# A change to a kernel

A Trainium2 kernel in raw Bass. Each change is traced through the code before it is run; then its result is given, and at the end why.

## The inputs

From the reference program:

~~~python
D_MODEL = 1024
BATCH = 1
SEQ = 256
DEPTH = 2
N_MIXERS = 2
N_SB_LAYERS = (DEPTH + 1) // 2
N_MLA_LAYERS = DEPTH // 2
Q_BLOCK = 128
EPS = 1e-6
SB_HEADS = 16
SB_HEAD_DIM = D_MODEL // SB_HEADS
MLA_HEADS = 16
MLA_Q_LORA = 256
MLA_KV_LORA = 128
MLA_NOPE_DIM = 64
MLA_ROPE_DIM = 32
MLA_V_DIM = 64
ROPE_THETA = 10000.0
D_FF = 2816
FFN_RESIDUAL_WEIGHT = 0.5
N_NORMS_PER_LAYER = 6
N_A_LAYERS = DEPTH // 2
N_B_LAYERS = DEPTH - N_A_LAYERS
PLE_DIM = 256
NORM_EPS = 1e-6
GATED_NORM_EPS = 1e-5
SSM_EXPAND = 2
D_INNER = SSM_EXPAND * D_MODEL
SSM_HEADDIM = 64
SSM_HEADS = D_INNER // SSM_HEADDIM
SSM_GROUPS = 8
SSM_HPG = SSM_HEADS // SSM_GROUPS
SSM_STATE = 128
CONV_K = 4
CONV_DIM = D_INNER + 2 * SSM_GROUPS * SSM_STATE
D_IN_PROJ = D_INNER + CONV_DIM + SSM_HEADS
SSD_CHUNK = 128
HEAD_DIM = 64
N_Q_HEADS = D_MODEL // HEAD_DIM
N_KV_HEADS = 2
Q_PER_KV = N_Q_HEADS // N_KV_HEADS
WINDOW = 128
ROT_DIM = HEAD_DIM // 4
ROPE_THETA_2 = 500000.0
PEER_HEADS = 8
N_KEYS = 128
def setup_inputs(seed=0):
    out = dict(first_inputs(seed))
    for name, value in second_inputs(seed + 1).items():
        if name != "x":
            out[name + "_2"] = value
    return out
def setup_inputs(seed=0):
    import zlib
    import numpy as np
    out = dict(_drawn_inputs(seed))
    spreads = {}
    factors = {'ssm_conv_b_2': 3.175,
     'ssm_D_2': 2.99,
     'kv_norm_2': 5.363,
     'kv_b_2': 5.688,
     'attn_norm_2': 8.0,
     'q_b_2': 8.0,
     'sinks_2': 8.0,
     'o_b_2': 15.421,
     'ple_norm_2': 6.93}
    for name, (base, spread) in spreads.items():
        noise = np.random.default_rng([zlib.crc32(name.encode()), seed]).standard_normal(out[name].shape)
        drawn = base * np.exp(spread * noise) if base else spread * noise
        out[name] = __import__('jax').numpy.asarray(drawn.astype(out[name].dtype))
    for name, factor in factors.items():
        out[name] = (out[name] * factor).astype(out[name].dtype)
    return out
~~~

## The kernel

This version passes the check below. Parts that the changes do not touch are left out, as marked.

~~~python
import concourse.bass as bass
from concourse import mybir
from contextlib import ExitStack
import numpy as np
F32 = mybir.dt.float32
F32R = mybir.dt.float32r
U32 = mybir.dt.uint32
I32 = mybir.dt.int32
ACT = mybir.ActivationFunctionType
ALU = mybir.AluOpType
AX = mybir.AxisListType
P = 128
D = 1024
# ... lines 14 to 28 left out
KEYS = 128
TOPK = 16
PH = 8
# ... lines 32 to 44 left out
def first_blocks():
    at, n = {}, 0
    for name, count in PARTS:
        at[name] = n
        n += count
    at["end"] = n
    return at
AT = first_blocks()
SLOTS = 4
FIRST_PART = {"ffn0": "ffn0", "sb": "sb_qkv", "ffn1": "ffn1", "ffn2": "ffn2", "mla": "mla_in", "ffn3": "ffn3",
# ... lines 55 to 59 left out
POOL_BLOCKS = {"sb": [24 + 8], "mla": [4 + 3, 2 + 8], "ssm": [], "peer0": [SUBS],
# ... lines 61 to 63 left out
LATE_BY_DVE = {AT[part] + k for part, ks in (("sb_out", (5, 7)), ("ple0_gate", (5, 7)), ("ple1_gate", (5, 7)),
                                             ("mla_in", (2, 3)), ("mla_uq", (2,))) for k in ks}
SECONDS = {AT[part] + 1 for part in FIRST_PART.values()}
TAIL = 4
# ... lines 68 to 82 left out
OWN_COLS = [("neg_strict", 3 * P), ("lo_incl", P), ("neg_causal", 3 * P), ("neg_window", 3 * P), ("kv_b", 256), ("neg_after", P), ("dt_bias", SH), ("a_log", SH), ("d_skip", SH),
            ("pT0", 2 * T), ("pT1", 2 * T), ("subkeys0", 2 * KEYS), ("subkeys1", 2 * KEYS)]
OWN_OF = {"sb": ("neg_strict", 4 * P), "mla": ("neg_causal", 3 * P), "swa": ("neg_window", 3 * P + 256),
          "ssm": ("neg_after", P + 3 * SH), "ple0": ("pT0", 2 * T), "ple1": ("pT1", 2 * T),
          "peer0": ("subkeys0", 2 * KEYS), "peer1": ("subkeys1", 2 * KEYS)}
def col_offsets():
    at, n = {}, 0
    for name, width in COLS:
        at[name] = (n, width)
        n += width
    at["end"] = (n, 0)
    for name, width in OWN_COLS:
        at[name] = (n, width)
        n += width
    return at
CAT = col_offsets()
NCOLS = CAT["end"][0]
ROWS = 11
EXPERT = 2 * D
UNITS = TB * PH
GROUP = 4
EVEN = [(k, k + GROUP) for k in range(0, TOPK, GROUP)]
FINE = [(k, k + 2) for k in range(0, TOPK - 2, 2)] + [(14, 15), (15, 16)]
FRONT = 4
# ... lines 107 to 115 stand in the diff
EARLY_GATE = {(PH + 6, 2): 0, (PH + 6, 3): 1, (PH + 7, 0): 2, (PH + 7, 1): 3}
BEFORE = {"ffn0": -1, "sb": 0, "ffn1": 1, "ffn2": 2, "mla": 3, "ffn3": 4, "ssm": 5, "peer0": 6, "ple0": 7, "kv": 8,
          "peer1": 9, "ple1": 10}
NORM_ROWS = ["ffn0", "sb", "ffn1", "ffn2", "ffn3"]
TURNED_APART = ["ffn1", "ffn2", "ffn3"]
AFTER_NORMED = ["sb", "ffn1", "ffn2", "mla", "ffn3"]
NORM_OF = {"ffn0": 0, "sb": 1, "ffn1": 2, "ffn2": 3, "mla": 4, "ffn3": 5, "ssm": 6, "peer0": 7, "ple0": 8,
           "kv": 9, "swa": 10, "peer1": 11, "ple1": 12}
def build_program(nc, stream, experts, x_in, pos_in, cols_in, rows_in, out):
    n_blocks = AT["end"]
    ctx = ExitStack()
    with ctx:
        def sb(name, shape, dt=F32):
            return ctx.enter_context(nc.sbuf_tensor(name, shape, dt))
        def sem(name):
            return ctx.enter_context(nc.semaphore(name))
        def placed():
            return -(-nc.sbuf_base // 32) * 32
        def plain(name, at, *dims):
            return nc.alloc_sbuf_tensor_at(name, [P, *dims], F32, offset=at)
        x = sb("x", [P, TB, D])
        hT_at = placed()
        hT = sb("hT", [P, 2, KD, T], F32R)
        hT_hi, hT_lo = hT[:, 0], hT[:, 1]
        ring = sb("ring", [P, RING, BLK])
# ... lines 141 to 150 left out
        arena = sb("arena", [P, SPACE])
# ... lines 152 to 170 left out
        def region(at, *dims):
            n = 1
            for d in dims:
                n *= d
            return split(arena[:, at:at + n], *dims), at + n
        in_arena = {}
        def rounded(name, at, *dims):
# ... lines 178 to 184 left out
            return in_arena[name, at][(slice(None),) * (1 + len(dims))], at + n
# ... lines 186 to 205 left out
        expert_landed = [sem(f"expert_landed{i}") for i in range(HELD)]
        xn, _ = region(0, TB, D)
        ang, _ = region(SPACE - 8 * D, 4, TB, 24)
        ARENA = TB * D
        S = {}
# ... lines 211 to 217 left out
        def sb_regions():
            return places(ARENA, ("own", (4, P)), ("oT", (2, KD, T)), ("v", (TB, D)), ("q", (2, T)),
                          ("k", (2, T)), ("az", (2, 384)), ("ez", (2, 384)), ("lz", (2, 384)), ("sp", (2, 384)),
                          ("z", (2, 2, 384)), ("t", (2, 384)), ("a", (2, 384)))
        def places(at, *wanted, limit=SPACE):
            r = {}
            for name, dims in wanted:
                r[name], at = rounded(name, at, *dims) if name in ROUNDED else region(at, *dims)
# ... lines 226 to 229 left out
        def ple_regions():
            return rounded("pT", ARENA + 2 * T, 2, 2, T)[0], region(ARENA + 6 * T, TB, D)[0]
        def attention_regions(a):
            own = ([("mp", (TB, MLA_IN)), ("cn", (TB, QL + KVL)), ("cT", (2, 3, T)), ("q", (TB, HEADS * QD)),
                    ("k", (TB, HEADS * QD)), ("v", (TB, HEADS * 64)), ("qkT", (2, 2, 512))] if a == 0 else
                   [("kv_b", (256,)), ("kv", (TB, 256)), ("kd", (TB, 2, P)), ("kT", (2, T)), ("q", (TB, D)), ("qT", (2, T)),
                    ("nsink", (HEADS,)), ("es", (2, 4))])
            return places(ARENA, ("own", (3 * P,)), *own, ("st", (2, 2, 384)), ("p", (2, 2, 384)), ("pT", (2, 384)), ("nm", (2, 4)),
                          ("su", (2, 4)), ("rc", (4,)), ("oT", (2, KD, T)), ("rot", (4, HEADS * 16)))
        def ssm_regions():
            r = places(ARENA, ("own", (P,)), ("dt_bias", (SH,)), ("a_log", (SH,)), ("d_skip", (SH,)),
                       ("later", (6 * P,)), ("zs", (TB, DI)), ("bc", (SG, 2, T)), ("tile", (4, T)), ("xs", (TB, DI)),
                       ("L", (SG, 2, HPG, P)), ("Bl", (SG, P)), ("X", (2, TB, T)), ("Xd", (2, T)), ("a2", (2, 64)),
                       ("st", (2, T)), ("t", (2, TB, T)), ("inter", (T,)), ("acc", (4, T)), ("u", (64,)), ("az", (64,)),
                       ("ez", (64,)), ("lz", (64,)), ("dt", (64,)), ("a", (64,)), ("acs", (64,)), ("nacs", (64,)),
                       ("de", (64,)), ("dte", (64,)), ("eacs", (64,)), ("eA", (SH,)), ("dtd", (SH,)))
            at = ARENA + P + 3 * SH + 6 * P + TB * DI + SG * 2 * T + 4 * T + TB * DI
            r["yT"] = rounded("yT", at, SG, 2, 2, T)[0]
            r["ta2"] = rounded("ta2", at - TB * DI, 2, 2, HPG, P)[0]
            return r
        def peer_regions():
            r = places(ARENA, ("own", (2 * KEYS,)), ("s", (TB, SUBS, KEYS)), ("s2", (2, KEYS)), ("sv", (2, TOPK)),
                       ("si", (2, TOPK)), ("cand", (256,)), ("cand2", (256,)), ("bs", (TOPK,)),
                       ("bp", (TOPK,)), ("pa", (2, TOPK)), ("pf", (2, TOPK)), ("eq", (2, TOPK, TOPK)),
                       ("pk", (2, TOPK)), ("at", (TOPK,)), ("idx", (2, TOPK)), ("e", (2, TOPK)), ("sum", (1,)),
# ... lines 255 to 260 stand in the diff
            return r
        second_projected = row[:, 0, :]
        def ple_xT(k, b):
            return ps[:, 4 + 2 * b + k // 4, (k % 4) * P:(k % 4 + 1) * P]
        def ple_gate_bank(b):
            return 4 - 2 * b
        block = ctx.enter_context(nc.Block())
        queries_in_w, queries_in_ring_hi = plain("queries_in_w", w_at, 2, BLK), plain("queries_in_ring_hi", ring_hi_at, SLOTS, BLK)
        low_of_h = plain("queries_in_h_lo", hT_at + 4 * KD * T, 2, BLK)
        h_for_queries = plain("h_for_queries", hT_at, KD, T)
        def raw(b):
            l, m = QUERY.get(b, (0, SLOTS))
            if m < 2:
                return region(0, 2, BLK)[0][:, m, :]
            if m < SLOTS:
                return peer_regions()["s"][:, m - 2, SUBS // 2:SUBS, :].rearrange("p m c -> p (m c)")
            if m < 2 * SLOTS:
                return ring[:, b % RING, :]
            if m < 2 * SLOTS + 2:
                return low_of_h[:, m - 2 * SLOTS, :]
            if m < 3 * SLOTS:
                return queries_in_w[:, m - 2 * SLOTS - 2, :]
            return queries_in_ring_hi[:, b % SLOTS, :]
        def turns_before(b):
            return b // RING - sum((b >= AT[f"peer{l}_q"] + SLOTS) + 2 * (b >= AT[f"peer{l}_q"] + SUBS) for l in range(2))
# ... lines 286 to 299 left out
        def part(b):
            if b in LAST_GATES:
                hi_lo = rounded("gate_parts", HELD_AT + LAST_GATES[b] % HELD * EXPERT, 2, BLK)[0]
# ... lines 303 to 327 left out
        lows_by = {v: n - KD * sum(v > NORM_OF[f"peer{l}"] for l in range(2)) for v, n in hT_by.items()}
# ... lines 329 to 332 left out
            def link(ins):
                n[0] += 1
                ins.then_inc(chain, 1)
                engine.wait_ge(chain, n[0])
            return link
        HALF = D // 2
        PIECES = ((0, slice(0, D)), (1, slice(0, HALF)), (1, slice(HALF, D)))
# ... lines 340 to 342 left out
        def wait_y(e, n, piece):
            if piece < 2:
                e.wait_ge(y_ready, 2 * n + piece + 1)
            elif LAYERS[n].startswith("peer"):
                e.wait_ge(of("expert_free"), PICKS * (int(LAYERS[n][-1]) + 1))
# ... lines 348 to 360 left out
        def late(n):
# ... lines 362 to 384 left out
        def own_before(name):
            return sum(n in OWN_OF for n in LAYERS[:LAYERS.index(name)])
        @block.sync
        def _(sp):
            sp.dma_start(x[:, :, :], x_in.rearrange("(b p) d -> p b d", p=P)).then_inc(x_loaded, 16)
            sp.dma_start(cols[:, :], cols_in[:, 0:NCOLS]).then_inc(cols_loaded, 16)
            sp.dma_start(pos[:, :], pos_in).then_inc(pos_loaded, 16)
            for j in range(RING):
                sp.dma_start(ring[:, j, :], stream[j]).then_inc(loaded[j], 16)
            b = RING
            while b < n_blocks:
                if b in OUTS:
                    first_query = AT[f"peer{OUTS[b]}_q"]
                    if OUTS[b] == 0:
                        sp.wait_ge(used, AT["ssm_z"])
                    else:
                        sp.wait_ge(of("swa_kv"), 1)
                    for m in (0, 1, 2 * SLOTS + 2, 2 * SLOTS + 3):
                        sp.dma_start(raw(first_query + m), stream[first_query + m]).then_inc(raw_loaded(first_query + m), 16)
                if b in QUERY:
                    l, m = QUERY[b]
                    if m == 0:
                        sp.wait_ge(used, AT["swa_out" if l else "ssm_out"])
                        for early in (2 * SLOTS, 2 * SLOTS + 1):
                            sp.dma_start(raw(b + early), stream[b + early]).then_inc(raw_loaded(b + early), 16)
                        if l == 0:
                            sp.wait_ge(of("ssm_yT_d"), 2 * SG)
                        else:
                            sp.wait_ge(of("att_o"), HEADS)
                        for early in (2, 3):
                            sp.dma_start(raw(b + early), stream[b + early]).then_inc(raw_loaded(b + early), 16)
                    if m < SLOTS or m // SLOTS == 2:
                        b += 1
                        continue
                    if m < 2 * SLOTS:
                        who, own = SPLIT[b - 2 * SLOTS][1:]
                        sp.wait_ge(lo_ready[who], own + 1)
                    else:
                        sp.wait_ge(used, AT[f"peer{l}_q"] - SLOTS + m % SLOTS + 1)
                    sp.dma_start(raw(b), stream[b]).then_inc(raw_loaded(b), 16)
                    b += 1
                    continue
                if b in NEXT_IN_RING:
                    sp.wait_ge(used, NEXT_IN_RING[b] + 1)
                    sp.dma_start(raw(b), stream[b]).then_inc(raw_loaded(b), 16)
                    b += 1
                    continue
                way = SPLIT.get(b - RING, (0, "used"))[1]
                end = b
                while end < n_blocks and end not in QUERY and (end == b or end not in OUTS) and SPLIT.get(end - RING, (0, "used"))[1] == way and (end == b or end not in HELD_BACK):
# ... lines 435 to 441 stand in the diff
                if turns < 2:
                    turns = 0
                else:
                    with sp.Fori(0, turns) as i:
                        for j in range(RING):
                            sp.wait_ge(free, i * RING + (first + j))
                            sp.dma_start(ring[:, (b + j) % RING, :], stream[bass.ds(i * RING + (b + j), 1)]
                                         .rearrange("a p n -> (a p) n")).then_inc(loaded[(b + j) % RING], 16)
                for j in range(turns * RING, end - b):
                    sp.wait_ge(free, first + j)
                    sp.dma_start(ring[:, (b + j) % RING, :], stream[b + j]).then_inc(loaded[(b + j) % RING], 16)
                b = end
            for n, (b, c) in enumerate((b, slice(h * HALF, (h + 1) * HALF)) for b in range(TB) for h in range(2)):
                sp.wait_ge(of("result"), n + 1)
                sp.dma_start(out[b * P:(b + 1) * P, c], xn[:, b, c]).then_inc(out_done, 16)
            sp.wait_ge(out_done, 16 * 2 * TB)
        @block.tensor
        def _(pe):
            ident = col("ident")
            pe.wait_ge(cols_loaded, 16)
            def turned(out, b, k):
                return pe.transpose(out, x[:, b, k * P:(k + 1) * P], ident)
            def normed_and_turned(out, b, k):
                return pe.matmul(out, x[:, b, k * P:(k + 1) * P], inverse_rms(b), start=True, stop=True)
# ... lines 466 to 490 left out
            def first_queries(l):
                base = AT[f"peer{l}_q"]
                both = region(0, 2, BLK)[0]
                for m in range(2):
                    wait_loaded(pe, base + m)
                for k in range(KD):
                    if k % 2 == 0:
                        pe.wait_ge(of("peer_hT0_a"), KD * l + k + 2)
                    last = pe.matmul(ps[:, 0, 0:T], parts_for_queries(k, slice(0, P)), both[:, :, k * P:(k + 1) * P],
# ... lines 500 to 507 left out
            def first_key_scores(l):
                R = peer_regions()
                subkeys = split(own_columns(f"peer{l}"), 2, KEYS)
# ... lines 511 to 547 left out
            def split_column_block(b, dst, i=None, per_turn=0, entering=None):
                wait_split(pe, b, i, per_turn)
                for k in range(KD):
                    if entering is not None:
                        wait_hT(entering, k)
                    c = slice(k * P, (k + 1) * P)
# ... lines 554 to 556 left out
            def split_column_pair(b, bank_at, i=None, per_turn=0, entering=None):
                wait_split(pe, b, i, per_turn)
                for k in range(KD):
                    if entering is not None:
                        wait_hT(entering, k)
                    hi, lo = ring_parts(b, slice(k * P, (k + 1) * P))
# ... lines 563 to 565 left out
            def h_tiles(k, b):
                t = slice(b * P, (b + 1) * P)
# ... lines 568 to 571 left out
            def by_rows(dst, tile, b, half, start, stop):
                return products(dst, tile, ring_parts(b, slice(half * 512, half * 512 + 512)), start, stop)
# ... lines 574 to 585 left out
            def last_row_blocks(first, n, tiles, wait=None, banks=0, beside=None):
                ks = range(max(n - TAIL, 0), n)
                for b, half in ((0, None), (1, 0), (1, 1)):
                    for k in ks:
# ... lines 590 to 599 left out
                        if half is not None and beside is not None:
                            beside(half, k - ks[0])
# ... lines 602 to 613 left out
            def w_tiles(k, b):
                t = slice(b * P, (b + 1) * P)
# ... lines 616 to 651 left out
            def stick_breaking():
# ... lines 653 to 662 left out
                def scores(j):
# ... lines 664 to 669 left out
                    for e in range(2):
                        z, h = ps[:, 2 * (j % 2) + e, :], slice(64 * e, 64 * e + 64)
# ... lines 672 to 674 left out
                def sums(j):
# ... lines 676 to 678 left out
                    for e in range(2):
                        r, sp_ = ps[:, 4 + e, :], R["sp"][:, e]
# ... lines 681 to 683 left out
                def values(j):
# ... lines 685 to 687 left out
                    for e in range(2):
                        o, a_ = ps[64 * e:64 * e + 64, 7, :], R["a"][:, e]
                        c = slice((2 * j + e) * 64, (2 * j + e) * 64 + 64)
# ... lines 691 to 694 left out
                def out_of_first(ks):
                    for k in ks:
# ... lines 697 to 700 left out
                def out_of_second(ks):
                    for k in ks:
# ... lines 703 to 722 left out
            def mla():
# ... lines 724 to 726 left out
                def latent_block(m, tb):
# ... lines 728 to 730 left out
                    for k in (2 * m, 2 * m + 1):
                        if tb == 0:
                            wait_hT(NORM_OF["mla"], k)
                        last = products(ps[:, tb, 0:MLA_IN], h_tiles(k, tb),
                                        ring_parts(b, slice((k % 2) * MLA_IN, (k % 2 + 1) * MLA_IN)),
# ... lines 736 to 752 left out
                for tb in range(TB):
                    pe.wait_ge(of("mla_cTs"), tb + 1)
                    pe.wait_ge(of("mla_cTl"), tb + 1)
                    for n in range(3):
# ... lines 757 to 763 left out
                        for k in range(2):
                            last = products(ps[:, 4 * tb + n, :], c_tiles(k, tb),
                                            ring_parts(b, slice(k * 512, (k + 1) * 512)), k == 0, k == 1)
# ... lines 767 to 770 left out
                for tb in range(TB):
                    pe.wait_ge(of(("mla_q_a", "mla_q_d")[tb]), 1)
                    for n in range(2):
# ... lines 774 to 776 left out
                        for half in range(2):
                            last = products(ps[:, 4 * tb + 2 * n + half, :], c_tiles(2, tb),
                                            ring_parts(b, slice(half * 512, (half + 1) * 512)), True, True)
# ... lines 780 to 787 left out
            def swa():
# ... lines 789 to 791 left out
                for k in range(KD):
# ... lines 793 to 796 left out
                    for tb in range(TB):
                        last = products(ps[:, 2 + tb, 0:256], h_tiles(k, tb),
                                        ring_parts(b, slice((k % 4) * 256, (k % 4 + 1) * 256)),
# ... lines 800 to 813 left out
            def head_pairs(a, R):
# ... lines 815 to 827 left out
                def scores(j):
# ... lines 829 to 831 left out
                    for e in range(2):
                        h = slice(64 * e, 64 * e + 64)
# ... lines 834 to 901 left out
            def ssm():
# ... lines 903 to 906 left out
                for k in range(KD):
                    wait_hT(NORM_OF["ssm"], k)
                    last = products(ps[0:SH, 3, 0:T], ring_parts(b, slice(k * SH, (k + 1) * SH)),
# ... lines 910 to 921 left out
                def sums(n):
                    into = ps[:, decay_in(n), :]
# ... lines 924 to 926 left out
                    for part in range(2):
                        pe.matmul(into, R["later"][:, 5 * P:6 * P], R["ta2"][:, n % 2, part].rearrange("p a b -> p (a b)"),
                                  start=part == 0, stop=False)
                    pe.matmul(into, R["later"][:, 0:P], R["later"][:, P:5 * P], start=False, stop=True)\
# ... lines 931 to 1011 left out
                def y_tiles(k, b):
                    t = slice(b * P, (b + 1) * P)
# ... lines 1014 to 1045 left out
            def peer(l):
# ... lines 1047 to 1049 left out
                subkeys = split(own_columns(f"peer{l}"), 2, KEYS)
# ... lines 1051 to 1053 left out
                def query_second(m):
                    if m == 0:
                        pe.wait_ge(of("peer_s0_read"), l + 1)
                    for k in range(KD):
                        if m == 0 and k % 2 == 0:
                            pe.wait_ge(hT_a, hT_by[v] + k + 2)
                        last = block_product(m, k, slice(P, T))
# ... lines 1061 to 1065 left out
                def query(m):
# ... lines 1067 to 1069 left out
                    for k in range(KD):
                        last = block_product(m, k, slice(0, T))
# ... lines 1072 to 1081 left out
                def values(n, group):
                    tb = n // PH
                    pe.wait_ge(of("peer_diag"), group_count(l, n, group) + 1)
                    for k in range(*groups_of(n)[group]):
                        first, end = n % PH == 0 and k == 0, n % PH == PH - 1 and k == TOPK - 1
                        v = R["held"][:, (PICKS * l + TOPK * n + k) % HELD, D:]
                        diag = R["diag"][:, k % (2 * GROUP), :]
                        lower = pe.matmul(ps[:, 2 * tb, :], diag, v[:, 0:HALF], start=first, stop=end)
                        if tb == 1 and (first or end):
                            lower.then_inc(y_ready, 1)
                        pe.matmul(ps[:, 2 * tb + 1, :], diag, v[:, HALF:D], start=first, stop=end)\
# ... lines 1093 to 1182 left out
        def _(act):
# ... lines 1184 to 1189 left out
            def squares(parts, into=arena):
                at = 0
                for n, (src, w) in enumerate(parts):
                    junk = into[:, at:at + w]
# ... lines 1194 to 1197 left out
            def square(src, into, stat, done=None, weight=1.0):
                last = act.activation(into, src, ACT.Square, scale=1.0 / (32.0 * weight), accum_out=ss[:, stat:stat + 1])
# ... lines 1200 to 1223 left out
            def statistics(n, weight=None):
# ... lines 1225 to 1229 left out
                if late(n):
# ... lines 1231 to 1244 left out
            def first_high_parts(n):
# ... lines 1246 to 1250 left out
                for k in range(KD):
                    if k % 2 == 0:
                        act.wait_ge(of("peer_xT0"), 4 * l + k // 2 + 1)
                    act.activation(parts_for_queries(k, slice(0, P)), in_xT(k)[:, 0:P], ACT.Copy, scale=gain(v, k))\
# ... lines 1255 to 1266 left out
            def norm_in(name):
# ... lines 1268 to 1272 left out
                into = attention_regions(1)["oT"][:, 0] if name == "swa" else hT_hi
                for k in range(KD):
# ... lines 1275 to 1279 left out
                    act.activation(into[:, k, :], in_xT(k, name), ACT.Copy, scale=gain(v, k)).then_inc(hT_a, 1)
# ... lines 1281 to 1292 left out
            def ffn(f, name):
# ... lines 1294 to 1297 left out
                hid = region(ARENA, 4, 2, T)[0]
# ... lines 1299 to 1361 left out
            def attention(a, R):
# ... lines 1363 to 1374 left out
                def exps(j):
# ... lines 1376 to 1378 left out
                    for e in range(2):
                        for tb in range(TB):
                            c = slice(0, P) if tb == 0 else slice(P, 3 * P)
# ... lines 1382 to 1474 left out
            def ssm():
# ... lines 1476 to 1526 left out
                def silu(j):
                    act.wait_ge(of("conv_taps"), 3 * j + 3)
                    if j < BC_TILES:
                        into = R["bc"][:, j // 2, j % 2, :]
                    else:
                        into = R["tile"][:, j % 4, :]
                        if j >= BC_TILES + 4:
                            act.wait_ge(of("ssm_xT"), (j - BC_TILES - 4) // 2 + 1)
                    act.activation(into, R["acc"][:, j % 4, :], ACT.Silu).then_inc(of("conv_done"), 1)
# ... lines 1536 to 1587 left out
            def peer(l):
# ... lines 1589 to 1592 left out
                def second_high_parts():
                    v = NORM_OF[f"peer{l}"]
                    for k in range(KD):
                        if k % 2 == 0:
                            act.wait_ge(xT_ready, KD * norms_before(v) + k + 2)
                        act.activation(parts_for_queries(k, slice(P, T)), in_xT(k)[:, P:T], ACT.Copy, scale=gain(v, k))\
# ... lines 1599 to 1621 left out
                def weights(n, group):
                    first, end = groups_of(n)[group]
                    act.wait_ge(of("peer_a"), group_count(l, n, group) + 1)
                    act.wait_ge(of("peer_gate"), UNITS * l + n + 1)
                    link(act.activation(R["g"][:, n % 2, first:end], R["a"][:, n % 2, first:end], ACT.Gelu))
                    for k in range(first, end):
# ... lines 1628 to 1630 left out
                    taken = PICKS * l + TOPK * n + end - 2 * GROUP
                    if taken > 0:
                        act.wait_ge(of("expert_free"), taken)
                    for k in range(first, end):
# ... lines 1635 to 1736 left out
        def _(dve):
# ... lines 1738 to 1746 left out
            def means(parts):
# ... lines 1748 to 1750 left out
                for a, b, scale, eps in parts:
                    last = dve.tensor_scalar(ms[:, a:b], ss[:, a:b], scale, eps, ALU.mult, ALU.add)
                last.then_inc(ms_ready, 1)
                return stats[0]
            def mean(b, eps):
# ... lines 1756 to 1758 left out
                if b == 0:
                    last = dve.tensor_scalar(ms[:, 0:1], ss[:, 0:1], 1.0, eps, ALU.mult, ALU.add)
                else:
                    last = dve.scalar_tensor_tensor(ms[:, 1:2], ss[:, 1:2], eps, ss[:, 2:3], ALU.add, ALU.add)
# ... lines 1763 to 1786 left out
            def add_normed(n, weight):
# ... lines 1788 to 1790 left out
                def update_columns(b, c):
                    return dve.scalar_tensor_tensor(x[:, b, c], xn[:, b, c], rs[:, b:b + 1], x[:, b, c],
                                                    ALU.mult, ALU.add)
# ... lines 1794 to 1801 left out
                dve.wait_ge(y_squared, sum(m in ("sb", "mla") or m.startswith("ffn") for m in LAYERS[:n + 1]))
                product(1)
                if late(n):
# ... lines 1805 to 1810 left out
                if late(n):
                    update_columns(1, slice(0, T)).then_inc(of("x_quarter"), 1)
                    update_columns(1, slice(T, HALF)).then_inc(x_ready, 1)
# ... lines 1814 to 1816 left out
                if not late(n):
                    second_half_scaled(n)
            def first_unit_begun(l):
                R = peer_regions()
                si, bp = R["si"].bitcast(U32), R["bp"].bitcast(U32)
# ... lines 1822 to 1828 left out
                dve.tensor_tensor(split(sums, 8, 8), best(0).unsqueeze(2).to_broadcast([P, 8, 8]),
                                  best(1).unsqueeze(1).to_broadcast([P, 8, 8]), ALU.add)
# ... lines 1831 to 1838 left out
            def first_unit_ended(l, first_stat):
                R = peer_regions()
                si, bp = R["si"].bitcast(U32), R["bp"].bitcast(U32)
# ... lines 1842 to 1847 left out
                    dve.max_index(si[:, c, 8:16], R["sv"][:, c, 8:16], R["s2"][:, c, :])
                link(dve.tensor_tensor(split(R["cand"], TOPK, TOPK),
                                       R["sv"][:, 0, :].unsqueeze(2).to_broadcast([P, TOPK, TOPK]),
                                       R["sv"][:, 1, :].unsqueeze(1).to_broadcast([P, TOPK, TOPK]), ALU.add))
                link(dve.tensor_copy(split(R["cand"], TOPK, TOPK)[:, 0:8, 0:8], split(left, 8, 8)))
                link(dve.max(R["bs"][:, 8:16], R["cand"]))
                dve.wait_ge(rs_ready, first_stat)
                dve.tensor_scalar(R["e"][:, 0, :], R["bs"], R["bs"][:, 0:1], rs[:, 0:1], ALU.subtract, ALU.mult)\
                   .then_inc(of("peer_e"), 1)
                link(dve.max_index(bp[:, 8:16], R["bs"][:, 8:16], R["cand"]))
                experts_of_picks(l, 0, 8, 16).then_inc(of("peer_idx"), 1)
            def experts_of_picks(l, n, first, end):
                R = peer_regions()
                si, bp, pa = R["si"].bitcast(U32), R["bp"].bitcast(U32)[:, first:end], R["pa"].bitcast(U32)
                wide, bits = (8, 3) if (first, end) == (0, 8) else (TOPK, 4)
                ks = slice(first, end)
                dve.tensor_scalar(pa[:, 0, ks], bp, bits, None, ALU.logical_shift_right)
                link(dve.tensor_scalar(pa[:, 1, ks], bp, wide - 1, None, ALU.bitwise_and))
                link(dve.tensor_copy(R["pf"][:, :, ks], pa[:, :, ks]))
                full = [P, 2, end - first, wide]
                eq = R["eq"][:, :, ks, 0:wide]
                iota = col("iota")[:, 0:wide].unsqueeze(1).unsqueeze(1).to_broadcast(full)
                link(dve.tensor_tensor(eq, R["pf"][:, :, ks].unsqueeze(3).to_broadcast(full), iota, ALU.is_equal))
                link(dve.tensor_tensor(eq, eq, si[:, :, 0:wide].unsqueeze(2).to_broadcast(full), ALU.mult))
# ... lines 1872 to 1879 stand in the diff
                    wait_y(dve, n, piece)
                    dve.tensor_tensor(x[:, b, c], x[:, b, c], y(b, c), ALU.add).then_inc((x_first, x_ready)[b], 1)
                update(0)
                if n + 1 == len(LAYERS):
                    update(1)
                    first_stat = mean(0, EPS)
                    update(2)
                    row_wait(1)
                    dve.wait_ge(rs_ready, first_stat)
                    scaled(n, 0, slice(0, HALF))
                    second_stat = mean(1, EPS)
                    scaled(n, 0, slice(HALF, D))
                    dve.wait_ge(rs_ready, second_stat)
                    scaled(n, 1)
                    scaled(n, 2)
                    return
                if LAYERS[n + 1].startswith("peer"):
                    l = int(LAYERS[n + 1][-1])
                    update(1)
                    mean_of_block(0)
                    first_unit_begun(l)
                    update(2)
                    return
# ... lines 1903 to 1905 left out
            def add_piece(n, y, piece):
                b, c = PIECES[piece]
                wait_y(dve, n, piece)
                dve.tensor_tensor(x[:, b, c], x[:, b, c], y(b, c), ALU.add).then_inc((x_first, x_ready)[b], 1)
# ... lines 1910 to 1926 left out
            def kept_kv(stat):
# ... lines 1928 to 1931 left out
                for tb in range(TB):
                    last = dve.scalar_tensor_tensor(R["kv"][:, tb, :], ps[:, 2 + tb, 0:256], rs[:, tb:tb + 1], R["kv_b"],
                                                    ALU.mult, ALU.add)
# ... lines 1935 to 1942 left out
            def ffn(f, name):
                norm_in(name)
                base, done = AT[name], FC * f
                hid, at = region(ARENA, 4, 2, T)
                sums = region(at, 2, T)[0]
                def gate(c, i=None):
                    dve.wait_ge(used, count(gate_block_of(base, c) + 1, i, 12))
                    dve.tensor_reduce(sums[:, 0, :].unsqueeze(2), both_halves(4 + 2 * (c % 2)), AX.X, ALU.add)\
# ... lines 1951 to 1953 left out
                def hidden(c, i=None):
                    silu, up = hid[:, 0, c % 2, :], hid[:, 3, c % 2, :]
                    dve.wait_ge(used, count(gate_block_of(base, c) + 2, i, 12))
                    dve.tensor_reduce(sums[:, 1, :].unsqueeze(2), both_halves(5 + 2 * (c % 2)), AX.X, ALU.add)\
# ... lines 1958 to 1982 left out
                for c, early, late in ((18, (54, 55), (56,)), (19, (57, 58), (59,)), (20, (60,), (61,)), (21, (62,), (63, 64))):
# ... lines 1984 to 1986 left out
                    for b in late:
# ... lines 1988 to 1992 left out
            def stick_breaking():
# ... lines 1994 to 2009 left out
                for j in range(pairs):
# ... lines 2011 to 2014 left out
                    dve.tensor_tensor(z, ps[:, 2 * (j % 2):2 * (j % 2) + 2, 0:384], mask, ALU.add)\
# ... lines 2016 to 2020 left out
                    dve.scalar_tensor_tensor(R["sp"], z, 0.0, R["lz"],
                                             ALU.max, ALU.add).then_inc(of("sb_sp"), 1)
# ... lines 2023 to 2035 left out
            def rotate(v, n, half, tb, at, tmp):
# ... lines 2037 to 2045 left out
                link(dve.tensor_tensor(x2, t[2], t[3], ALU.add))
            def angles():
                TWO_PI, MAGIC = 2 * np.pi, 1.5 * 2.0 ** 23
                c1 = 6.28125
                c2 = float(np.float32(np.round((TWO_PI - c1) * 2.0 ** 22) / 2.0 ** 22))
                c3 = float(np.float32(TWO_PI - c1 - c2))
# ... lines 2052 to 2059 left out
                link(dve.tensor_scalar(a[1], a[0], float(1 / TWO_PI), MAGIC, ALU.mult, ALU.add))
                link(dve.tensor_scalar(a[2], a[1], MAGIC, None, ALU.subtract))
                for c in (c1, c2, c3):
                    link(dve.scalar_tensor_tensor(a[0], a[2], -c, a[0], ALU.mult, ALU.add))
                link(dve.tensor_scalar(a[1], a[0], 3.1415925, -3.1415925, ALU.min, ALU.max))
                link(dve.scalar_tensor_tensor(a[2], a[1], -1.0, a[1], ALU.mult, ALU.max))
                dve.tensor_scalar(a[3], a[2], -1.0, float(np.pi / 2), ALU.mult, ALU.add).then_inc(of("angle"), 1)
            def attention(a, R):
                pairs, n0 = HEADS // 2, a * (HEADS // 2)
                scale = float(QD) ** -0.5 if a == 0 else 0.125
                own_wait("swa" if a else "mla")
                neg = R["own"].unsqueeze(1).to_broadcast([P, 2, 384])
                def masked(j):
# ... lines 2073 to 2076 left out
                    dve.scalar_tensor_tensor(st, ps[:, 6:8, 0:384], scale, neg, ALU.mult, ALU.add).then_inc(of("att_st"), 1)
# ... lines 2078 to 2085 left out
                def normed(j):
                    dve.wait_ge(of("att_p"), n0 + j + 1)
                    su, p = R["su"][:, j % 2], R["p"][:, j % 2]
                    if a:
                        link(dve.tensor_tensor(su, su, R["es"][:, j % 2], ALU.add))
# ... lines 2091 to 2112 left out
            def mla():
# ... lines 2114 to 2122 left out
                def low_latents(tb):
                    dve.wait_ge(of("mla_cTs"), tb + 1)
                    t = slice(tb * P, (tb + 1) * P)
# ... lines 2126 to 2154 left out
            def swa():
# ... lines 2156 to 2168 left out
                for b in range(TB):
                    dve.tensor_tensor(x[:, b, :], x[:, b, :], row[:, 1, :], ALU.add)
                dve.wait_ge(used, AT["swa_q"] + KD)
                row_wait(0)
                for tb in range(TB):
                    last = dve.scalar_tensor_tensor(R["q"][:, tb, :], bank(2 * tb, 2), rs[:, tb:tb + 1], row[:, 0, :],
                                                    ALU.mult, ALU.add)
# ... lines 2176 to 2181 left out
                add(LAYERS.index("swa"), lambda b, c: bank(2 * b, 2)[:, c])
            def ssm():
# ... lines 2184 to 2193 left out
                dve.tensor_tensor(heads(R["u"]), heads(ps[:, 4, P:P + 2 * SH]), R["dt_bias"].unsqueeze(1).to_broadcast(two),
                                  ALU.add).then_inc(of("ssm_u"), 1)
# ... lines 2196 to 2200 left out
                link(dve.scalar_tensor_tensor(R["dt"], R["u"], 0.0, R["lz"], ALU.max, ALU.add))
# ... lines 2202 to 2223 left out
                def taps(j):
                    dve.wait_ge(of("conv_acc"), j + 1)
                    for k in range(3):
# ... lines 2227 to 2229 left out
                        dve.scalar_tensor_tensor(R["acc"][:, j % 4, d:T], ps[:, j % 3, 0:T - d], cols[:, o:o + 1],
                                                 R["acc"][:, j % 4, d:T], ALU.mult, ALU.add).then_inc(of("conv_taps"), 1)
# ... lines 2232 to 2258 left out
                def outputs(g):
                    o = slice(g * T, (g + 1) * T)
# ... lines 2261 to 2265 left out
                    link(dve.tensor_tensor(split(ps[:, 5, :], TB, T), split(ps[:, 5, :], TB, T), R["t"][:, g % 2], ALU.add))
                    link(dve.tensor_tensor(ps[:, 5, T:2 * T], ps[:, 5, T:2 * T], R["inter"], ALU.add))
                    dve.tensor_tensor(R["zs"][:, :, o], R["zs"][:, :, o], split(ps[:, 5, :], TB, T), ALU.mult)\
                       .then_inc(of("sg_done"), 1)
                def mean_of(g):
                    stats[0] += 1
                    dve.wait_ge(ss_ready, stats[0])
                    c = slice(2 * g, 2 * g + 2)
                    stat_cols.append((2 * g, 2 * g + 2))
                    dve.tensor_scalar(ms[:, c], ss[:, c], 1.0, 1e-5, ALU.mult, ALU.add).then_inc(ms_ready, 1)
# ... lines 2276 to 2299 left out
                add(LAYERS.index("ssm"), lambda b, c: bank(2 * b, 2)[:, c])
# ... lines 2301 to 2314 left out
            def peer(l):
                R = peer_regions()
                si, bp = R["si"].bitcast(U32), R["bp"].bitcast(U32)
# ... lines 2318 to 2325 left out
                def top_keys(n):
                    tb, m = n // PH, n % PH * 2
                    dve.wait_ge(of("peer_s"), SUBS * l + m + 2)
                    link(top16(range(2), lambda c: R["s"][:, tb, m + c, :], lambda c: R["s2"][:, c, :],
                               lambda c, o: R["sv"][:, c, o:o + 8], lambda c, o: si[:, c, o:o + 8]))
                def top_pairs(n):
                    link(dve.tensor_tensor(split(R["cand"], TOPK, TOPK),
                                           R["sv"][:, 0, :].unsqueeze(2).to_broadcast([P, TOPK, TOPK]),
                                           R["sv"][:, 1, :].unsqueeze(1).to_broadcast([P, TOPK, TOPK]), ALU.add))
                    link(top16(range(1), lambda b: R["cand"], lambda b: R["cand2"],
                               lambda b, o: R["bs"][:, o:o + 8], lambda b, o: bp[:, o:o + 8]))
                    dve.tensor_tensor(R["e"][:, n % 2, :], R["bs"], R["bs"][:, 0:1].to_broadcast([P, TOPK]),
                                      ALU.subtract).then_inc(of("peer_e"), 1)
                def experts_of(n):
                    experts_of_picks(l, n, 0, TOPK).then_inc(of("peer_idx"), 1)
                def gates(n):
                    e = R["e"][:, n % 2, :]
                    dve.wait_ge(of("peer_ex"), UNITS * l + n + 1)
                    link(dve.tensor_reduce(R["sum"], e, AX.X, ALU.add))
                    link(dve.reciprocal(R["rc"], R["sum"]))
                    dve.tensor_scalar(R["gate"][:, n % 2, :], e, R["rc"], None, ALU.mult)\
                       .then_inc(of("peer_gate"), 1)
                def dots(n, group):
                    h = bank(4 + 2 * (n // PH), 2)
# ... lines 2350 to 2356 stand in the diff
                def ple_low_parts(b, high, count_before, done):
                    v, t = NORM_OF[f"ple{l}"], slice(b * P, (b + 1) * P)
                    for k in range(KD):
                        if k % 4 == 0:
                            dve.wait_ge(high, count_before + k + 4)
                        dve.scalar_tensor_tensor(hT_lo[:, k, t], ple_xT(k, b), gain(v, k),
                                                 hT_hi[:, k, t].bitcast(F32), ALU.mult, ALU.subtract).then_inc(done, 1)
                first_stat = stats[0]
                mean_of_block(1)
                first_unit_ended(l, first_stat)
                stats_before[f"peer{l}"] = stats[0]
                dve.wait_ge(hT_a, hT_by[NORM_OF[f"peer{l}"]] + KD)
                rows_in_psum(0)
                for n in range(UNITS):
                    dots(n, 0)
                    gates(n)
                    if n + 1 < UNITS:
                        top_keys(n + 1)
                    dots(n, 1)
                    if n + 1 < UNITS:
                        top_pairs(n + 1)
                    dots(n, 2)
                    if n + 1 < UNITS:
                        experts_of(n + 1)
# ... lines 2381 to 2403 left out
            def ple(l):
# ... lines 2405 to 2410 left out
                add(LAYERS.index(f"ple{l}"), gated)
# ... lines 2412 to 2424 left out
                    {"mla": mla, "swa": swa, "ssm": ssm}[name]()
                elif name.startswith("peer"):
                    peer(int(name[-1]))
                elif name.startswith("ple"):
                    ple(int(name[-1]))
            n_stats[0] = stats[0]
        @block.gpsimd
        def _(pool):
            pool.wait_ge(cols_loaded, 16)
            def powers(first, end):
                for n in range(first, end):
                    a, b = stat_cols[n]
                    pool.wait_ge(ms_ready, n + 1)
                    pool.tensor_tensor(rs[:, a:b], ms[:, a:b], col("nhalf")[:, a:b], ALU.pow).then_inc(rs_ready, 1)
            def lows(first, end):
                whole = min([b for b in LATE_BY_DVE if first <= b < end], default=end) - first
                turns = whole // SLOTS if whole > SLOTS else 0
                if turns:
                    with pool.Fori(0, turns) as i:
                        for b in range(SLOTS):
                            make_lo(pool, first + b, i, SLOTS)
                for b in range(first + turns * SLOTS, end):
                    if b not in LATE_BY_DVE:
                        make_lo(pool, b)
# ... lines 2449 to 2462 stand in the diff
                gather(0, range(8))
                powers(at - 1, at)
                pool.wait_ge(of("peer_idx"), UNITS * l + 1)
                gather(0, range(8, TOPK))
                for n in range(1, UNITS):
                    pool.wait_ge(of("peer_idx"), UNITS * l + n + 1)
                    if n == PH + 5:
                        powers(at, at + 1)
                    for group, (first, end) in enumerate(EVEN):
                        gather(n, range(first, end))
                        if PH + 3 <= n < PH + 3 + SLOTS and group == 1:
                            make_lo(pool, AT[f"ple{l}_proj"] + n - PH - 3)
                        if n == PH + 7 and group in (0, 1):
                            make_lo(pool, AT[f"ple{l}_gate"] + 2 + group)
            def state_space(at):
                first = AT["ssm_xbc"] + BC_TILES
                lows(AT["ssm_z"], first)
                for i in range(DI // P):
                    make_lo(pool, first + i)
                    if i >= 10 and i % 2 == 0:
                        powers(at + (i - 10) // 2, at + (i - 10) // 2 + 1)
                for k in range(DI // P):
                    make_lo(pool, AT["ssm_out"] + k)
                    if k % 2 and 3 + k // 2 < SG:
                        powers(at + 3 + k // 2, at + 4 + k // 2)
            at = 0
            for name, n in stats_before.items():
                if name.startswith("peer"):
# ... lines 2491 to 2494 left out
                    continue
                powers(at, n)
                at = n
                if name == "ssm":
# ... lines 2499 to 2501 left out
                    continue
                if not name.startswith("ple"):
                    wait_x(pool, BEFORE[name], 2)
                if name == "mla":
# ... lines 2506 to 2514 left out
                    continue
                first, done, end = AT[FIRST_PART[name]], SLOTS + 2 if name.startswith("ple") else 1, POOL_BLOCKS[name][0]
                ahead = min(end, done + (1 if name.startswith(("ple", "ffn")) or name == "kv" else 3))
# ... lines 2518 to 2520 left out
                lows(first + ahead, first + end)
# ... lines 2522 to 2534 left out
def feed_forward(w_in, w_out):
    cols, down = by_columns(w_in), by_rows(w_out)
    gate, up = cols[:FC], cols[FC:]
    early = FC - TAIL
    def ups(first, end):
        return np.stack([gate[first:end], up[first:end]], 1).reshape(-1, P, BLK)
# ... lines 2541 to 2567 left out
    after = np.where(i <= j, f(0), neg)
# ... lines 2569 to 2586 left out
def laid_out(inputs):
# ... lines 2588 to 2592 left out
    return {"stream": weight_stream(a),
            "experts": np.concatenate([a["peer_u_2"], a["peer_v_2"]], 2).reshape(-1, EXPERT), "x_in": np.ascontiguousarray(a["x"][0]),
# ... lines 2595 to 2607 left out
~~~

## The check

Each version is built for the chip and then run in the instruction-level simulator with its race detector on. The run must end, and the outputs must be finite and agree with the reference within bounds. A version can fail by a data race, a semaphore race, a deadlock, NaN or inf, wrong values, a read of memory that it has not written, or a refusal by the build. The simulator fills memory that was never written with NaN and refuses most reads of bytes that still belong to an earlier tile.

## Change 1, to the kernel above

~~~diff
--- before.py
+++ after.py
@@ -107,9 +107,15 @@
 PICKS = UNITS * TOPK
 HELD = 11
 HELD_AT = 8088
+EXTRA_AT = HELD_AT + HELD * EXPERT
+IN_TWO = 12
+LOWER = 8192
+OUT_OF_RANGE = float(1 << 20)
 SPACE = 31808
 QUERY = {AT[f"peer{l}_q"] + m: (l, m) for l in range(2) for m in range(SUBS)}
 NEXT_IN_RING = {AT[f"peer{l}_q"] + SUBS + i: AT[f"peer{l}_q"] + SLOTS + i for l in range(2) for i in range(RING)}
+def landed(g):
+    return 16 * sum(1 + (h % TOPK == IN_TWO) for h in range(g % HELD, g + 1, HELD))
 OUTS = {AT["ssm_out"]: 0, AT["swa_out"]: 1}
 HELD_BACK = {AT[f"ple{l}_gate"] + 4: PICKS * (l + 1) - 3 for l in range(2)}
 LAST_GATES = {AT[f"ple{l}_gate"] + 4 + i: PICKS * (l + 1) - HELD + i for l in range(2) for i in range(4)}
@@ -255,6 +261,8 @@
                        ("rc", (1,)), ("gate", (2, TOPK)), ("a", (2, TOPK)), ("g", (2, TOPK)), ("w", (2, TOPK)),
                        limit=HELD_AT)
             r["held"], _ = region(HELD_AT, HELD, EXPERT)
+            r["upper"], at = region(EXTRA_AT, 2, TOPK)
+            r["past"], at = region(at, TOPK)
             r["q0"] = r["cand"]
             r["diag"] = split(row[:, 1, :], 2 * GROUP, P)
             r["qT"] = pick[:, 0:2, :]
@@ -435,7 +443,7 @@
                     end += 1
                 if b in HELD_BACK:
                     pick_of = HELD_BACK[b]
-                    sp.wait_ge(expert_landed[pick_of % HELD], 16 * (pick_of // HELD + 1))
+                    sp.wait_ge(expert_landed[pick_of % HELD], landed(pick_of))
                 first = b - RING + 1 if way == "used" else SPLIT[b - RING][2] + 1
                 free = used if way == "used" else lo_ready[way]
                 turns = (end - b) // RING
@@ -1872,8 +1880,13 @@
                 link(dve.tensor_reduce(R["pk"][:, :, ks].unsqueeze(3), eq, AX.X, ALU.add))
                 link(dve.scalar_tensor_tensor(R["at"][:, ks], R["pk"][:, 0, ks], float(KEYS), R["pk"][:, 1, ks],
                                               ALU.mult, ALU.add))
-                return dve.tensor_scalar(R["idx"].bitcast(U32)[:, n % 2, ks], R["at"][:, ks], float(KEYS * KEYS * l), None,
-                                         ALU.add)
+                base = float(KEYS * KEYS * l)
+                if end == TOPK:
+                    late = slice(IN_TWO, IN_TWO + 1)
+                    link(dve.tensor_scalar(R["past"][:, late], R["at"][:, late], float(LOWER), OUT_OF_RANGE, ALU.is_lt, ALU.mult))
+                    dve.scalar_tensor_tensor(R["upper"].bitcast(U32)[:, n % 2, late], R["past"][:, late], base, R["at"][:, late],
+                                             ALU.add, ALU.add)
+                return dve.tensor_scalar(R["idx"].bitcast(U32)[:, n % 2, ks], R["at"][:, ks], base, None, ALU.add)
             def add(n, y):
                 def update(piece):
                     b, c = PIECES[piece]
@@ -2350,7 +2363,7 @@
                     for k in range(*groups_of(n)[group]):
                         g = PICKS * l + TOPK * n + k
                         u = R["held"][:, g % HELD, 0:D]
-                        dve.wait_ge(expert_landed[g % HELD], 16 * (g // HELD + 1))
+                        dve.wait_ge(expert_landed[g % HELD], landed(g))
                         last = dve.scalar_tensor_tensor(u, u, 1.0, h, ALU.mult, ALU.mult,
                                                         accum_out=R["a"][:, n % 2, k:k + 1])
                     last.then_inc(of("peer_a"), 1)
@@ -2449,14 +2462,28 @@
             def expert_rows(l, at):
                 R = peer_regions()
                 base = AT[f"peer{l}_q"]
-                idx = R["idx"].bitcast(U32)
+                idx, upper = R["idx"].bitcast(U32), R["upper"].bitcast(U32)
                 def gather(n, ks):
                     for k in ks:
                         g = PICKS * l + TOPK * n + k
                         if g >= HELD:
                             pool.wait_ge(of("expert_free"), g - HELD + 1)
+                        into = R["held"][:, g % HELD, :]
+                        if k != IN_TWO:
+                            pool.indirect_dma_start(into, None, experts,
+                                                    bass.IndirectOffsetOnAxis(ap=idx[:, n % 2, k:k + 1], axis=0))\
+                                .then_inc(expert_landed[g % HELD], 16)
+                            continue
+                        pool.indirect_dma_start(into, None, experts,
+                                                bass.IndirectOffsetOnAxis(ap=idx[:, n % 2, k:k + 1], axis=0),
+                                                bounds_check=KEYS * KEYS * l + LOWER - 1, oob_is_err=False)\
+                            .then_inc(expert_landed[g % HELD], 16)
+                    if IN_TWO in ks:
+                        g = PICKS * l + TOPK * n + IN_TWO
+                        pool.wait_ge(expert_landed[g % HELD], landed(g) - 16)
                         pool.indirect_dma_start(R["held"][:, g % HELD, :], None, experts,
-                                                bass.IndirectOffsetOnAxis(ap=idx[:, n % 2, k:k + 1], axis=0))\
+                                                bass.IndirectOffsetOnAxis(ap=upper[:, n % 2, IN_TWO:IN_TWO + 1], axis=0),
+                                                bounds_check=2 * KEYS * KEYS - 1, oob_is_err=False)\
                             .then_inc(expert_landed[g % HELD], 16)
                 pool.wait_ge(of("peer_idx0"), l + 1)
                 pool.wait_ge(used, base)
~~~

### Trace

1. The diff, hunk by hunk.
 - Constants: `EXTRA_AT`, `IN_TWO = 12`, `LOWER = 8192`, `OUT_OF_RANGE` (2^20), and `landed(g)`.
 - `peer_regions`: new arena pieces `upper` (2, 16) and `past` (16) after `held`.
 - SP: the `HELD_BACK` wait on `expert_landed` uses `landed`.
 - DVE `experts_of_picks`: for `end == TOPK`, writes `past[12]` and `upper[n % 2, 12]` before `idx`.
 - DVE `dots`: waits `landed(g)`.
 - Pool `gather`: pick 12 of each unit is fetched by two bounded gathers into one slot, with a Pool wait between.

2. Space and aliasing. `EXTRA_AT` = 8088 + 11 * 2048 = 30616. `upper` ends at 30648, `past` at 30664, below `SPACE` = 31808, so `arena` does not grow. What else lives there? `held` stops at 30616, and `places(..., limit=HELD_AT)` bounds the rest of the peer's regions. The `gate_parts` blocks start at held slots, and two 1024-wide halves fill at most one slot.
 The SSM regions do reach that far. With ARENA = 2048, own and the three SH pieces and `later` give 3040; zs 7136, bc 11232, tile 12256, xs 16352, L 24544, Bl 25568, X 26592, Xd 27104, a2 27232, st 27744, t 28768, inter 29024, acc 30048. Eight pieces of 64 end at 30560, `de` at 30624, `dte` at 30688. The written columns are 30628, 30644 and 30660, all within `dte`.
 Can a late SSM reader of `dte` meet the new DVE write? DVE reaches `experts_of_picks(l, 0, 8, 16)` only after `add(LAYERS.index("ssm"), ...)`, whose `wait_y` needs the output product; that product needs `yT`, derived from the gated group outputs. The intermediate `dte` use precedes those. Some of those lines are left out, but this dependency chain is the data flow itself, and `held` (from 8088) already lies over `bc`, `xs` and `L` under the same ordering.

3. `landed` by hand. PICKS = 16 * 16 = 256, a multiple of 16, so `h % TOPK` is k in both layers. Slot 1: g=1 gives 16. g=12: h=1, 12 gives 16*(1+2) = 48. g=23 (k=7): 64. For g=253: slot 0, h = 0, 11, ..., 253, each counted once plus one more for every h with k=12. The sum includes every increment ever posted to that slot up to g. The count carries into layer 1 since g = 256*l + ... and the range begins at `g % HELD`. SP waits on g=253 (k=13), whose own row has one increment; the total is reachable and not exceeded before it lands.

4. Index arithmetic. `at` is in 0..16383, written by the linked `scalar_tensor_tensor` for `ks`. In the first unit `ks` = 8:16 contains 12; the earlier call with end 8 skips the branch, and no gather of picks 0..7 uses `upper`. `past` = (at < 8192) * 2^20, linked before its read. `upper` = past + base + at.
 Layer 0, at = 100: idx 100 <= 8191, so the first gather fetches; upper = 1048676 > 32767, so the second skips. at = 8192: idx 8192 > 8191 skips; upper 8192 is fetched. Layer 1, at = 16383: idx 32767 > 24575 skips; upper 32767 <= 32767 is fetched. at = 8191: idx 24575 equals the bound and is fetched. Each partition is written by exactly one gather, provided that an index above `bounds_check` with `oob_is_err=False` is skipped; the Trainium skill does not say, and the argument names indicate that. All values are below 2^24, where the VectorE page says integers stay exact. The operands are SBUF fp32 with a uint32 output, the conversion `idx` already used.

5. Is `upper` visible when Pool reads it? The `upper` write is not linked, and `peer_idx` is incremented by the following `tensor_scalar` into `idx`. Pool waits `of("peer_idx")`, `UNITS * l + n + 1`. ScalarE and VectorE queues are strict FIFO on the PSUM page, and the increment sits on the later engine instruction, so its completion follows the write. The VectorE page's stale-read warning concerns a consumer with no semaphore, which is not the case here: `idx` does not read `upper`. That closes on the increment's placement.

6. Can `upper[n % 2]` be overwritten while a gather still reads it? The write for n+2 follows `dots(n+1, 2)`. `dots(n+1, 0)` waits for rows that Pool gathers only after unit n's last gather was issued, but issue is not completion. The dots of unit n that include k=12 wait `landed(g)`, which counts the second gather; unit n's dots must precede unit n+1's, since DVE runs `for n in range(UNITS)` (the tail of the body is left out). Both gathers of pick 12 have then completed. `past` is touched by DVE alone, with linked instructions between one unit's read and the next unit's write.

7. The two gathers into one slot. The DMA page warns that two DMAs through one engine are not ordered, and that two in flight on one semaphore make counts ambiguous. Here Pool waits `landed(g) - 16` before the second. For g=12 that is 32: 16 from g=1 and 16 from the first gather. Could something else raise it? The next user of slot 1 is g=23, which comes later on Pool and waits `expert_free` >= 13. The former user, g=1, was consumed, since the first gather waited `expert_free` >= 2. Picks 13, 14 and 15, issued in between, use slots 2, 3 and 4. Middle trip, unit 5: g=92, slot 4; h = 4, 15, ..., 92, and Pool's target is the preceding total plus 16. Last, g=508, slot 2, behaves alike. DVE's wait of 48 for g=12 needs both halves.

8. Deadlock. The second gather of pick 12 now stands behind pick 15, which waits `expert_free` >= 16n + 5, so picks up to k=4 must be consumed. That needs the dots, weights and values of groups 0 and 1 (for FINE, groups up to (4, 6)), none of which reads pick 12. ACT's `taken` for end=8 is 16n, reaching only the prior unit. DVE arrives at pick 12 only in its later group, after `dots(n, 2)` and `experts_of(n+1)`. In unit 0, `gather(0, range(8, TOPK))` waits `peer_idx`, which DVE posts before any dots; pick 15 needs 5 free, supplied by picks 0..4. No cycle appears. `powers` and `make_lo` only follow the gather of group 3 or lie in other groups, so they are delayed a little.

9. Unwritten memory. At g=12 slot 1 already holds g=1's row; skipped partitions keep old bytes until the second gather. DVE and PE read after both. The `expert_free` wait also orders the old readers of the slot before both new writers.

10. Names: `late` in `experts_of_picks` is a local slice, and the printed body makes no call to `late(n)`. `base` in `expert_rows` and in the helper are separate. Left-out lines could hold another `expert_landed` count; none is printed unchanged.

11. Forecast: a pass. The riskiest access is the second gather into the same held slot, closed by `pool.wait_ge(expert_landed[g % HELD], landed(g) - 16)` together with DVE's `landed(g)`. The remaining doubt is how the builder and simulator treat bounded gathers that skip partitions.

Verdict before the run: it passes the check (chance of passing: 80 in 100).

### Result

The version passed the check. It also gave the right result on a Trainium2 chip.

## Why change 1 passed

A near version failed with a data race:

~~~text
RaceCondition: Single-core race (core 0)
WRITE(arena) without proper synchronization with prior op WRITE(arena) that updates expert_landed1 to 32, but this WRITE only waited on expert_landed1 >= 16. Both are SDMA packets (numbered per (queue, engine) ring, over the whole run, in the order their producers registered them): prior is packets on SWDGE queue 0 (qPoolDynamic) engines 0,1,2,3,4,5,6,7,8,9,10,11,12,13,14,15 (#12 on engine 0); current is packets on SWDGE queue 0 (qPoolDynamic) engines 0,1,2,3,4,5,6,7,8,9,10,11,12,13,14,15 (#13 on engine 0): same ring (engine 0), but no packet from #12 up to (not including) #13 carries DMB or W [cut]
[cut]
~~~

From that version to this one (the hunks that bear on the fault; 3 others are left out):

~~~diff
--- before.py
+++ after.py
@@ -116,5 +116,5 @@
 NEXT_IN_RING = {AT[f"peer{l}_q"] + SUBS + i: AT[f"peer{l}_q"] + SLOTS + i for l in range(2) for i in range(RING)}
 def landed(g):
-    return 16 * sum(1 + (h % TOPK >= SPLIT_FROM) for h in range(g % HELD, g + 1, HELD))
+    return 16 * sum(1 + (h % TOPK == IN_TWO) for h in range(g % HELD, g + 1, HELD))
 OUTS = {AT["ssm_out"]: 0, AT["swa_out"]: 1}
 HELD_BACK = {AT[f"ple{l}_gate"] + 4: PICKS * (l + 1) - 3 for l in range(2)}
@@ -2479,6 +2479,9 @@
                                                 bounds_check=KEYS * KEYS * l + LOWER - 1, oob_is_err=False)\
                             .then_inc(expert_landed[g % HELD], 16)
-                        pool.indirect_dma_start(into, None, experts,
-                                                bass.IndirectOffsetOnAxis(ap=upper[:, n % 2, k:k + 1], axis=0),
+                    if IN_TWO in ks:
+                        g = PICKS * l + TOPK * n + IN_TWO
+                        pool.wait_ge(expert_landed[g % HELD], landed(g) - 16)
+                        pool.indirect_dma_start(R["held"][:, g % HELD, :], None, experts,
+                                                bass.IndirectOffsetOnAxis(ap=upper[:, n % 2, IN_TWO:IN_TWO + 1], axis=0),
                                                 bounds_check=2 * KEYS * KEYS - 1, oob_is_err=False)\
                             .then_inc(expert_landed[g % HELD], 16)
~~~

The weak place is pick 12's slot, which two gathers on one Pool queue now write. The DMA page of the Trainium skill states the rule: two DMAs through the same engine and queue are not ordered; the issuer must wait on the first one's semaphore.

The near version issued the second gather directly after the first. Its message fits g = 12, slot 1. Pick 1 brings `expert_landed1` to 16 and the first half brings it to 32. The second half "only waited on expert_landed1 >= 16", likely inherited through `expert_free`, because DVE had waited 16 before consuming pick 1.

This version puts `pool.wait_ge(expert_landed[g % HELD], landed(g) - 16)` before the second gather. `landed(12)` is 16 * (1 + 2) = 48, so the wait asks for 32, exactly the missing first half. No later user of slot 1 can fill that count: the next is g = 23, issued afterwards and held until `expert_free` reaches 13. Readers wait for 48, so they see both halves.

By the index arithmetic each partition takes its row from one half only. The message nevertheless reports the two arena writes as a race. Whether the near version would go wrong on a chip was not run.

The trace in hindsight. Step 7 decided it: it applied the DMA ordering rule and counted 32 for g = 12, which matches the near version's message. 

Step 4 rested on reading `oob_is_err=False` as a skip, a guess from the argument names; the right result in the simulator and on the chip supports it for these inputs. Steps 2, 6 and 8 leaned partly on left-out lines (the end of the SSM, the rest of the unit loop, `groups_of`); the pass shows no race or deadlock there in the simulator. Step 5 closed on FIFO order and the increment on the later DVE instruction; the clean run agrees.

To carry over. When a change lets a second DMA name as its destination the same slot that an earlier DMA on the same queue is still filling, check that the issuer waits for the earlier one's full semaphore count, even if, as with these bounded gathers, the indices are meant to give the two different rows. Recount that value with the extra increments included.
